# A change to a kernel

A Trainium2 kernel in Tile. Each change is traced through the code before it is run; then its result is given, and at the end why.

## The inputs

From the reference program:

~~~python
D_MODEL = 1024
BATCH = 1
SEQ = 512
DEPTH = 1
CHUNK = 64
M_HEADS = 4
M_HEAD_DIM = 256
M_WIDTH = M_HEADS * M_HEAD_DIM
SB_HEADS = 8
SB_HEAD_DIM = 128
SB_WIDTH = SB_HEADS * SB_HEAD_DIM
CONV_WIDTH = 4
Q_BLOCK = 128
N_BRANCH = 2
EPS = 1e-6
SPLIT_SIZES = (M_WIDTH, M_WIDTH, M_WIDTH,
               M_HEADS, M_HEADS,
               M_WIDTH, M_WIDTH,
               SB_WIDTH, SB_WIDTH, SB_WIDTH,
               SB_WIDTH,
               N_BRANCH * D_MODEL)
IN_COLS = 5 * M_WIDTH + 2 * M_HEADS + 4 * SB_WIDTH + N_BRANCH * D_MODEL
kernel_name = "hybrid_mlstm_stickbreaking_gated_merge"
_drawn_inputs = setup_inputs
def setup_inputs(seed: int = 0) -> dict:
    key = jax.random.key(seed)
    ks = jax.random.split(key, 13)
    f32 = jnp.float32
    x = jax.random.normal(ks[0], (BATCH, SEQ, D_MODEL), f32)
    norm_w = 1.0 + 0.02 * jax.random.normal(ks[1], (D_MODEL,), f32)
    w_in = jax.random.normal(ks[2], (D_MODEL, IN_COLS), f32) * D_MODEL ** -0.5
    b_in = 0.02 * jax.random.normal(ks[3], (IN_COLS,), f32)
    f_start = 3 * M_WIDTH + M_HEADS
    b_in = b_in.at[f_start:f_start + M_HEADS].add(jnp.linspace(3.0, 6.0, M_HEADS, dtype=f32))
    conv_w = jax.random.normal(ks[4], (CONV_WIDTH, 2 * M_WIDTH), f32) * CONV_WIDTH ** -0.5
    conv_b = 0.02 * jax.random.normal(ks[5], (2 * M_WIDTH,), f32)
    mlstm_norm_w = 1.0 + 0.02 * jax.random.normal(ks[6], (M_WIDTH,), f32)
    sb_q_norm_w = 1.0 + 0.02 * jax.random.normal(ks[7], (SB_HEAD_DIM,), f32)
    sb_k_norm_w = 1.0 + 0.02 * jax.random.normal(ks[8], (SB_HEAD_DIM,), f32)
    w_proj_m = jax.random.normal(ks[9], (M_WIDTH, D_MODEL), f32) * M_WIDTH ** -0.5
    w_proj_s = jax.random.normal(ks[10], (SB_WIDTH, D_MODEL), f32) * SB_WIDTH ** -0.5
    w_out = jax.random.normal(ks[11], (D_MODEL, D_MODEL), f32) * D_MODEL ** -0.5
    return {"x": x, "norm_w": norm_w, "w_in": w_in, "b_in": b_in,
            "conv_w": conv_w, "conv_b": conv_b, "mlstm_norm_w": mlstm_norm_w,
            "sb_q_norm_w": sb_q_norm_w, "sb_k_norm_w": sb_k_norm_w,
            "w_proj_m": w_proj_m, "w_proj_s": w_proj_s, "w_out": w_out}
def setup_inputs(seed=0):
    import zlib
    import numpy as np
    out = dict(_drawn_inputs(seed))
    spreads = {}
    factors = {'norm_w': 5.746,
     'conv_b': 8.0,
     'mlstm_norm_w': 8.0,
     'sb_q_norm_w': 8.0,
     'sb_k_norm_w': 8.0}
    for name, (base, spread) in spreads.items():
        noise = np.random.default_rng([zlib.crc32(name.encode()), seed]).standard_normal(out[name].shape)
        drawn = base * np.exp(spread * noise) if base else spread * noise
        out[name] = __import__('jax').numpy.asarray(drawn.astype(out[name].dtype))
    for name, factor in factors.items():
        out[name] = (out[name] * factor).astype(out[name].dtype)
    return out
~~~

## The kernel

This version passes the check below. Parts that the changes do not touch are left out, as marked.

~~~python
from contextlib import ExitStack
import concourse.bass as bass
import concourse.tile as tile
from concourse import mybir
from concourse._compat import with_exitstack
from concourse.masks import make_identity
F32 = mybir.dt.float32
FR = mybir.dt.float32r
BF = mybir.dt.bfloat16
AF = mybir.ActivationFunctionType
OP = mybir.AluOpType
D = 1024
T = 512
KT = 8
TB = 4
NQK = 18
EPS = 1e-6
C_MQ, C_MK, C_MV, C_MI, C_MF, C_MO, C_MZ = 0, 1024, 2048, 3072, 3076, 3080, 4104
C_SQ, C_SK, C_SV, C_SZ, C_GM, C_GS = 5128, 6152, 7176, 8200, 9224, 10248
SB_START = [10, 13, 16, 19, 31, 33, 36, 39]
M_START = [52, 56, 70, 76]
GATES_PREP, GATES_START = 3, 4
TURNED = {("q", 0), ("q", 1), ("k", 1)}
REST = {11, 16, 20, 23, 24, 32, 44, 64}
AHEAD, LOADS = 2, 4
@with_exitstack
def tile_hybrid_layer(
    ctx: ExitStack,
    tc: tile.TileContext,
    x: bass.AP,
    norm_w: bass.AP,
    w_in: bass.AP,
    b_in: bass.AP,
    conv_w: bass.AP,
    conv_b: bass.AP,
    mlstm_norm_w: bass.AP,
    sb_q_norm_w: bass.AP,
    sb_k_norm_w: bass.AP,
    w_proj_m: bass.AP,
    w_proj_s: bass.AP,
    w_out: bass.AP,
    out: bass.AP,
):
    nc = tc.nc
    xf = x.flatten_outer_dims()
    of = out.flatten_outer_dims()
    def pool(name, bufs=1, **k):
        return ctx.enter_context(tc.tile_pool(name=name, bufs=bufs, **k))
    cst = pool("cst")
    hp = pool("hp")
    sp = pool("sp")
    mp = pool("mp")
    tiny = pool("tiny", 4)
    psd = pool("psd", 4, space=bass.MemoryType.PSUM)
    psa = pool("psa", 4, space=bass.MemoryType.PSUM)
    ctx.enter_context(tc.manual_schedule())
    BUFS = {"stg": 3, "wh": 3, "wl": 3, "tmp": 2, "acc": 1, "om": 3, "P5": 2, "A": 4,
            "qk": 9, "vh": 5, "vl": 5, "y": 16, "brow": 1}
    MISC = {"om", "tmp", "acc", "brow", "stg"}
    def blk(tag, dt=F32, shape=(512,), name=None, p=128):
        where = mp if tag in MISC else sp
        return where.tile([p] + list(shape), dt, name=name or tag, tag=tag, bufs=BUFS[tag])
    def two(tag, dt=F32, name=None):
        t = blk(tag, dt, (2, 512), name=name)
        return t[:, 0, :], t[:, 1, :]
    def dense_ps():
        return psd.tile([128, 512], F32, name="dps", tag="dps")
    def att_ps():
        return psa.tile([128, 512], F32, name="aps", tag="aps")
    def mm3(ps, ah, al, bh, bl, first, last):
        nc.tensor.matmul(ps, ah, bh, start=first, stop=False)
        nc.tensor.matmul(ps, ah, bl, start=False, stop=False)
        nc.tensor.matmul(ps, al, bh, start=False, stop=last)
    def split(src, hi, lo):
        nc.scalar.activation(hi, src, AF.Copy)
        nc.vector.tensor_tensor(lo, src, hi.bitcast(F32), op=OP.subtract)
    class Unit:
        def __init__(self, src, c0, rows=None):
            if rows is None:
                self.ap = src[:, c0:c0 + 128].rearrange("(k p) c -> p k c", p=128)
                self.shape = [KT, 128]
            else:
                self.ap = src[rows:rows + 256, c0:c0 + 512].rearrange("(k p) c -> p k c", p=128)
                self.shape = [2, 512]
            self.slow = None
            self.heavy = False
            self.by_dma = False
        def load(self, tag="stg"):
            self.st = blk(tag, shape=self.shape)
            nc.sync.dma_start(self.st, self.ap)
        def split(self):
            self.wh = blk("wh", FR, self.shape)
            self.wl = blk("wl", FR, self.shape)
            if self.by_dma:
                nc.scalar.activation(self.wh, self.st, AF.Copy)
                nc.scalar.activation(self.wl, self.st, AF.Copy, scale=-1.0)
                nc.gpsimd.dma_start(out=self.wl, in_=self.st, accum_op=OP.add)
            else:
                split(self.st, self.wh, self.wl)
    units = []
    def chan_group(src, c0, n, mov, evac, slow=None):
        for ct in range(n // 128):
            u = Unit(src, c0 + 128 * ct)
            def mm(half, u=u, ct=ct):
                if half == 0:
                    u.ps = dense_ps()
                for k in range(4 * half, 4 * half + 4):
                    mh, ml = mov(k)
                    mm3(u.ps, u.wh[:, k, :], u.wl[:, k, :], mh, ml, k == 0, k == KT - 1)
            u.mm = mm
            u.evac = lambda u=u, ct=ct: evac(ct, u.ps)
            u.slow = slow
            units.append(u)
    def tok_group(src, c0, sta, evac, first=False, b0=None, row=None):
        ps = [None] * TB
        n0 = len(units)
        def evacs(ps):
            rest = None
            for tb in range(TB):
                then = evac(tb, ps[tb])
                if rest:
                    rest()
                rest = then
            if rest:
                rest()
        if row is not None:
            later.setdefault(n0 + (0 if first else 2), []).append(lambda: row.append(bias_row(b0)))
        if first:
            for tb in range(TB):
                u = Unit(src, c0, 256 * tb)
                u.evac = lambda tb=tb: evac(tb, f_ps[tb])
                units.append(u)
            return
        for g in range(4):
            u = Unit(src, c0, 256 * g)
            def mm(half, u=u, g=g):
                for tb in (2 * half, 2 * half + 1):
                    if g == 0:
                        ps[tb] = dense_ps()
                    for i in range(2):
                        k = 2 * g + i
                        sh, sl = sta(k, tb)
                        mm3(ps[tb], sh, sl, u.wh[:, i, :], u.wl[:, i, :], k == 0, k == KT - 1)
            u.mm = mm
            u.heavy = g == 3
            u.evac = (lambda: evacs(ps)) if g == 3 else (lambda: None)
            units.append(u)
    def h_mov(k):
        return hh[:, k, :], hl[:, k, :]
    def h_sta(k, tb):
        ts = slice(tb * 128, (tb + 1) * 128)
        return hh[:, k, ts], hl[:, k, ts]
    later = {}
    now = [0]
    def defer(n, fn):
        later.setdefault(now[0] + n, []).append(fn)
    x_t = []
    def load_x(tb):
        xt = sp.tile([128, D], F32, name="x", tag="A", bufs=4)
        n = D // 2 if tb == 0 else D
        for c in range(0, D, n):
            nc.sync.dma_start(xt[:, c:c + n], xf[tb * 128:(tb + 1) * 128, c:c + n])
        x_t.append(xt)
    load_x(0)
    v_rows = blk("y", shape=(128,), p=98, name="v_rows")
    b_rows = blk("y", shape=(128,), p=56, name="b_rows")
    def rows(dst, lo, src, n):
        nc.sync.dma_start(dst[lo:lo + n, :], src.rearrange("(r p) -> r p", p=128))
    rows(v_rows, 0, norm_w, 8)
    ident = cst.tile([128, 128], F32, name="ident")
    make_identity(nc, ident)
    mhalf = cst.tile([128, 8], F32, name="mhalf")
    nc.gpsimd.memset(mhalf, -0.5)
    vec = cst.tile([128, 98], F32, name="vec")
    bvec = cst.tile([128, 56], F32, name="bvec")
    qkw = cst.tile([128, 1], F32, name="qkw")
    gbias = cst.tile([36, 1], F32, name="gbias")
    nw_t = cst.tile([128, 8], F32, name="nw_t")
    def norm_vec():
        vp = att_ps()
        nc.tensor.transpose(vp[:, 0:8], v_rows[0:8, :], ident[0:8, 0:8])
        nc.vector.tensor_copy(nw_t, vp[:, 0:8])
    def load_vecs():
        for j in range(4):
            rows(v_rows, 8 + 16 * j, conv_w[j], 16)
        rows(v_rows, 72, conv_b, 16)
        rows(v_rows, 88, mlstm_norm_w, 8)
        rows(v_rows, 96, sb_q_norm_w, 1)
        rows(v_rows, 97, sb_k_norm_w, 1)
        rows(b_rows, 0, b_in[0:2048], 16)
        rows(b_rows, 16, b_in[C_MO:C_MO + 2048], 16)
        rows(b_rows, 32, b_in[C_SZ:C_SZ + 3072], 24)
        nc.gpsimd.memset(gbias, 0.0)
        nc.sync.dma_start(gbias[0:4, :], b_in[C_MI:C_MI + 4].rearrange("(p o) -> p o", o=1))
        nc.sync.dma_start(gbias[32:36, :], b_in[C_MF:C_MF + 4].rearrange("(p o) -> p o", o=1))
    def turn_vecs():
        vp = att_ps()
        nc.tensor.transpose(vp[:, 0:98], v_rows, ident[0:98, 0:98])
        nc.tensor.transpose(vp[:, 98:154], b_rows, ident[0:56, 0:56])
        nc.vector.tensor_copy(vec, vp[:, 0:98])
        nc.vector.tensor_copy(bvec, vp[:, 98:154])
        nc.vector.scalar_tensor_tensor(qkw, vec[:, 96:97], 128 ** -0.5, vec[:, 97:98],
                                       op0=OP.mult, op1=OP.mult)
    def cw(j, ct):
        return vec[:, 8 + 16 * j + ct:9 + 16 * j + ct]
    def cb(ct):
        return vec[:, 72 + ct:73 + ct]
    def mnw(ct):
        return vec[:, 88 + ct:89 + ct]
    def bias(ct):
        return bvec[:, ct:ct + 1]
    hh = hp.tile([128, KT, T], FR, name="hh", tag="hh")
    hl = hp.tile([128, KT, T], FR, name="hl", tag="hl")
    def rstd(dst, ssq, n, eps):
        nc.gpsimd.tensor_scalar(dst, ssq, 1.0 / n, eps, op0=OP.mult, op1=OP.add)
        nc.gpsimd.tensor_tensor(dst, dst, mhalf[:, 0:dst.shape[1]], op=OP.pow)
    def x_scale(tb):
        xs = tiny.tile([128, 4], F32, name="xs", bufs=2)
        ssq, r = xs[:, 0:2], xs[:, 2:3]
        xn = x_t[tb]
        junk = blk("om", BF, (D,), name="junk")
        if tb == 0:
            for i in range(2):
                c = slice(i * D // 2, (i + 1) * D // 2)
                nc.scalar.activation(junk[:, c], xn[:, c], AF.Square, accum_out=ssq[:, i:i + 1])
            nc.gpsimd.tensor_tensor(ssq[:, 0:1], ssq[:, 0:1], ssq[:, 1:2], op=OP.add)
        else:
            nc.scalar.activation(junk, xn, AF.Square, accum_out=ssq[:, 0:1])
        rstd(r, ssq[:, 0:1], D, EPS)
        nc.vector.tensor_scalar(xn, xn, r, None, op0=OP.mult)
    def x_turn(tb):
        ts = slice(tb * 128, (tb + 1) * 128)
        xn = x_t[tb]
        for g in range(2):
            ks = slice(4 * g, 4 * g + 4)
            tp = att_ps()
            for j in range(4):
                kt = g * 4 + j
                nc.tensor.transpose(tp[:, j * 128:(j + 1) * 128], xn[:, kt * 128:(kt + 1) * 128], ident)
            dh = hh[:, ks, ts]
            nc.vector.tensor_tensor(dh, tp.rearrange("p (k t) -> p k t", k=4),
                                    nw_t[:, ks].unsqueeze(2).to_broadcast([128, 4, 128]), op=OP.mult)
            for j in range(4):
                k = 4 * g + j
                nc.vector.scalar_tensor_tensor(hl[:, k, ts], tp[:, j * 128:(j + 1) * 128], nw_t[:, k:k + 1],
                                               hh[:, k, ts].bitcast(F32), op0=OP.mult, op1=OP.subtract)
    def bias_row(c0):
        b = blk("brow")
        nc.sync.dma_start(b, bass.AP(tensor=b_in.tensor, offset=b_in.offset + c0, ap=[[0, 128], [1, 512]]))
        return b
    y_s = [None] * 8
    y_m = [None] * 8
    done = set()
    class SbSet:
        def __init__(self, s):
            self.s = s
            self.raw = {"q": [], "k": []}
            self.r = []
            self.v = []
            self.tz = {"q": [], "k": []}
        def z_group(self):
            def evac(ct, ps):
                sg = blk("tmp")
                b = bias(32 + 4 * self.s + ct)
                nc.scalar.activation(sg, ps, AF.Sigmoid, bias=b)
                t = blk("y", name="ys")
                nc.vector.scalar_tensor_tensor(t, ps, b, sg, op0=OP.add, op1=OP.mult)
                y_s[4 * self.s + ct] = t
            chan_group(w_in, C_SZ + 512 * self.s, 512, h_mov, evac)
        def qk_group(self, name, c0):
            row = []
            half = []
            def evac(tb, ps):
                if tb % 2 == 0:
                    half.extend(two("qk", name=name + "raw"))
                t = half[tb]
                nc.vector.tensor_tensor(t, ps, row[0], op=OP.add)
                self.raw[name].append(t)
                def norm():
                    ssq = tiny.tile([128, 4], F32, name="ssq", bufs=2)
                    rr = tiny.tile([128, 8], F32, name="r" + name, bufs=8 if name == "q" else 4)
                    r = rr[:, 0:4]
                    junk = blk("acc", BF, (128,), name="sqj")
                    for h in range(4):
                        nc.scalar.activation(junk, t[:, h * 128:(h + 1) * 128], AF.Square,
                                             accum_out=ssq[:, h:h + 1])
                    rstd(r, ssq, 128, EPS)
                    if name == "q":
                        rn = rr[:, 4:8]
                        nc.gpsimd.tensor_scalar(rn, r, -1.0, None, op0=OP.mult)
                        self.r.append((r, rn))
                        if (name, self.s) in TURNED and tb == TB - 1:
                            defer(1, lambda: self.turn(name, 0))
                    else:
                        def scale():
                            for h in range(4):
                                hs = slice(h * 128, (h + 1) * 128)
                                nc.vector.tensor_scalar(t[:, hs], t[:, hs], r[:, h:h + 1], None, op0=OP.mult)
                            if tb == TB - 1:
                                if (name, self.s) in TURNED:
                                    self.turn(name, 0)
                                else:
                                    done.add(("k", self.s))
                        defer(1, scale)
                if tb < 2 or name == "q" and self.s == 0:
                    norm()
                else:
                    defer(1, norm)
            tok_group(w_in, c0 + 512 * self.s, h_sta, evac, name == "q" and self.s == 0, c0 + 512 * self.s, row)
        def turn(self, name, g):
            ty = sp.tile([128, 8, TB, 32], F32, name="ty", tag="A", bufs=4)
            for tb in range(TB):
                nc.vector.transpose(ty[:, :, tb, :],
                                    self.raw[name][tb][:, 256 * g:256 * g + 256].rearrange("p (x j) -> p x j", j=32))
            def move():
                tz = blk("qk", F32, (2, 4, 128), name="tz")
                self.tz[name].append(tz)
                src = ty.rearrange("p (h b) i j -> p b h (i j)", h=2)
                for b in range(4):
                    for a in range(4):
                        q = nc.gpsimd if self.s and a % 2 else nc.sync
                        q.dma_start(tz[32 * b:32 * b + 32, :, a, :], src[32 * a:32 * a + 32, b])
            defer(1, move)
            if g == 0:
                defer(1 if name == "k" else 2, lambda: self.turn(name, 1))
            elif name == "k":
                defer(3, lambda: done.add(("k", self.s)))
        def v_group(self):
            row = []
            def evac(tb, ps):
                t = blk("tmp")
                nc.vector.tensor_tensor(t, ps, row[0], op=OP.add)
                vh = blk("vh", FR, (576,))[:, 0:512]
                vl = blk("vl", FR)
                nc.scalar.activation(vh, t, AF.Copy)
                self.v.append((vh, vl))
                if tb == TB - 1:
                    done.add(("v", self.s))
                return lambda: nc.vector.tensor_tensor(vl, t, vh.bitcast(F32), op=OP.subtract)
            tok_group(w_in, C_SV + 512 * self.s, h_sta, evac, False, C_SV + 512 * self.s, row)
        def head(self, h):
            hs = slice(h * 128, (h + 1) * 128)
            tr = []
            for name in ("q", "k"):
                th, tl = own = two("qk", FR, name=name + "tt")
                if (name, self.s) in TURNED:
                    tp = self.tz[name][h // 2][:, h % 2].rearrange("p a (i j) -> p i a j", j=32)
                    th, tl = [x.rearrange("p (i a j) -> p i a j", a=4, j=32) for x in own]
                    if name == "q" and h % 2 == 0:
                        z = self.tz[name][h // 2]
                        nc.vector.tensor_scalar(z, z, qkw, None, op0=OP.mult)
                else:
                    tp = att_ps()
                    for tb in range(TB):
                        nc.tensor.transpose(tp[:, tb * 128:(tb + 1) * 128], self.raw[name][tb][:, hs], ident)
                if name == "q" and not (name, self.s) in TURNED:
                    nc.scalar.activation(th, tp, AF.Copy, scale=qkw)
                    nc.vector.scalar_tensor_tensor(tl, tp, qkw, th.bitcast(F32), op0=OP.mult, op1=OP.subtract)
                else:
                    split(tp, th, tl)
                tr.append(own)
            yield
            (qh, ql), (kh, kl) = tr
            a_all = sp.tile([128, 1280], F32, name="a_all", tag="A", bufs=4)
            a_t = [a_all[:, 64 * i * (i + 1):64 * (i + 1) * (i + 2)] for i in range(TB)]
            def score(i, zp):
                n = (i + 1) * 128
                ts = slice(i * 128, n)
                mm3(zp, qh[:, ts], ql[:, ts], kh[:, 0:n], kl[:, 0:n], True, True)
            def weigh(i, zp):
                n = (i + 1) * 128
                ts = slice(i * 128, n)
                r, rn = self.r[i]
                om = blk("om", shape=(516,))
                be = a_t[i]
                nc.scalar.activation(om[:, 0:n], zp, AF.Sigmoid, scale=rn[:, h:h + 1])
                nc.gpsimd.memset(om[:, n:n + 1], 1.0)
                nc.gpsimd.affine_select(out=om[:, ts], in_=om[:, ts], compare_op=OP.is_gt, fill=1.0,
                                        base=0, channel_multiplier=1, pattern=[[-1, 128]])
                nc.scalar.activation(be, zp, AF.Sigmoid, scale=r[:, h:h + 1])
                nc.gpsimd.affine_select(out=be[:, ts], in_=be[:, ts], compare_op=OP.is_gt, fill=0.0,
                                        base=0, channel_multiplier=1, pattern=[[-1, 128]])
                back = om[:, 0:n][:, ::-1]
                nc.vector.tensor_tensor_scan(back, back, back, 1.0, op0=OP.mult, op1=OP.bypass)
                nc.vector.tensor_tensor(be, be, om[:, 1:n + 1], op=OP.mult)
            z3, z01 = att_ps(), att_ps()
            score(3, z3)
            score(0, z01[:, 0:128])
            score(1, z01[:, 128:384])
            weigh(3, z3)
            weigh(0, z01[:, 0:128])
            yield
            slot = {}
            for j in range(TB):
                for i in range(j, TB):
                    slot[i, j] = len(slot)
            ay = sp.tile([128, 4, 10, 32], F32, name="ay", tag="A", bufs=4)
            def blocks(i):
                for j in range(i + 1):
                    nc.vector.transpose(ay[:, :, slot[i, j], :],
                                        a_t[i][:, j * 128:(j + 1) * 128].rearrange("p (a j) -> p a j", j=32))
            z2 = att_ps()
            score(2, z2[:, 0:384])
            blocks(3)
            blocks(0)
            weigh(1, z01[:, 128:384])
            weigh(2, z2[:, 0:384])
            yield
            for i in (1, 2):
                blocks(i)
            yield
            az = sp.tile([128, 4, 10, 32], F32, name="az", tag="P5", bufs=2)
            for b in range(4):
                for a in range(4):
                    nc.sync.dma_start(az[32 * a:32 * a + 32, b, :, :], ay[32 * b:32 * b + 32, a, :, :])
                if b == 1:
                    yield
            yield
            yield
            while not ("v", self.s) in done:
                yield
            a_parts = {}
            def turn(js):
                n0, n1 = slot[js[0], js[0]], slot[TB - 1, js[-1]] + 1
                at = (n1 - n0) * 128
                ah, al = blk("y", FR, name="ath"), blk("y", FR, name="atl")
                split(az[:, :, n0:n1, :].rearrange("p b i j -> p i b j"),
                      *[x[:, 0:at].rearrange("p (i b j) -> p i b j", b=4, j=32) for x in (ah, al)])
                for j in js:
                    o, n = (slot[j, j] - n0) * 128, T - j * 128
                    a_parts[j] = ah[:, o:o + n], al[:, o:o + n]
            turn((0,))
            turn((1,))
            yield
            op = att_ps()
            def apply(j):
                vh, vl = self.v[j]
                mm3(op[:, j * 128:], vh[:, hs], vl[:, hs], *a_parts[j], j == 0, j == TB - 1)
            apply(0)
            apply(1)
            turn((2, 3))
            yield
            apply(2)
            apply(3)
            y = y_s[4 * self.s + h]
            nc.vector.tensor_tensor(y, op, y, op=OP.mult)
    NH = 4
    sel = cst.tile([128, NH, 128], FR, name="sel")
    rb2 = cst.tile([128, T], FR, name="rb2")
    c_lag = [cst.tile([128, TB, NH], F32, name=f"c_lag{k}") for k in range(TB)]
    em = cst.tile([128, TB, NH], F32, name="em")
    gst = blk("y", shape=(KT, 8), name="gst")
    wg_t = []
    def gates_fill():
        wg = blk("P5", FR, (KT, 128), name="wg")
        nc.gpsimd.memset(wg.bitcast(F32), 0.0)
        sel32 = blk("y", shape=(NH, 128), name="sel32", p=36)
        nc.gpsimd.memset(sel32, 1.0)
        for r in (slice(0, 4), slice(32, 36)):
            nc.gpsimd.affine_select(out=sel32[r], in_=sel32[r], compare_op=OP.is_equal, fill=0.0, base=0,
                                    channel_multiplier=1, pattern=[[-1, 4], [0, 128]])
        nc.gpsimd.memset(sel.bitcast(F32), 0.0)
        nc.gpsimd.memset(rb2.bitcast(F32), 0.0)
        wg_t.extend([wg, sel32])
    def gates_prep():
        wg, sel32 = wg_t
        for c in range(2):
            src = gst[:, :, 4 * c:4 * c + 4]
            nc.vector.tensor_copy(wg[:, :, 32 * c:32 * c + 4], src)
            nc.vector.tensor_tensor(wg[:, :, 64 + 32 * c:68 + 32 * c], src,
                                    wg[:, :, 32 * c:32 * c + 4].bitcast(F32), op=OP.subtract)
        nc.vector.tensor_copy(sel[0:4], sel32[0:4])
        nc.vector.tensor_copy(sel[32:36], sel32[32:36])
    def gates():
        def row(name, p=4):
            return blk("y", name=name, p=p)
        wg = wg_t[0]
        ps = att_ps()
        for k in range(KT):
            nc.tensor.matmul(ps, wg[:, k, :], hh[:, k, :], start=k == 0, stop=False)
            nc.tensor.matmul(ps, wg[:, k, :], hl[:, k, :], start=False, stop=k == KT - 1)
        g1 = row("g1", 36)
        nc.scalar.activation(g1, ps[64:100, :], AF.Copy)
        g2 = row("g2", 36)
        nc.vector.scalar_tensor_tensor(g2, ps[0:36, :], gbias, g1, op0=OP.add, op1=OP.add)
        gi = g2[0:4, :]
        yield
        fp = att_ps()
        for j in range(TB):
            nc.tensor.transpose(fp[:, 4 * j:4 * j + 4], g2[32:36, j * 128:(j + 1) * 128], ident[32:36, 32:36])
        def col(name):
            return tiny.tile([128, 16], F32, name=name, bufs=1)
        f, u, w, p = col("gf"), col("gu"), col("gw"), col("gp")
        nc.vector.tensor_copy(f, fp[:, 0:16])
        nc.scalar.activation(u, f, AF.Abs)
        nc.scalar.activation(u, u, AF.Exp, scale=-1.0)
        nc.scalar.activation(w, u, AF.Sigmoid)
        yield
        nc.vector.tensor_scalar(w, u, 2.0, None, op0=OP.add)
        nc.vector.reciprocal(w, w)
        nc.vector.tensor_tensor(u, u, w, op=OP.mult)
        nc.vector.tensor_tensor(w, u, u, op=OP.mult)
        nc.vector.tensor_scalar(p, w, 2.0 / 17, 2.0 / 15, op0=OP.mult, op1=OP.add)
        for c in (13, 11, 9, 7, 5, 3, 1):
            nc.vector.tensor_tensor(p, p, w, op=OP.mult)
            nc.vector.tensor_scalar(p, p, 2.0 / c, None, op0=OP.add)
        nc.vector.tensor_tensor(u, u, p, op=OP.mult)
        nc.vector.scalar_tensor_tensor(f, f, 0.0, u, op0=OP.min, op1=OP.subtract)
        yield
        lp = att_ps()
        for j in range(TB):
            nc.tensor.transpose(lp[0:4, j * 128:(j + 1) * 128], f[:, 4 * j:4 * j + 4], ident)
        f = row("gl")
        nc.vector.tensor_copy(f, lp[0:4, :])
        yield
        m = row("gm")
        nc.vector.tensor_tensor_scan(m, f, gi, 0.0, op0=OP.add, op1=OP.max)
        msk = row("gk")
        nc.vector.memset(msk, 1.0)
        nc.vector.memset(msk.rearrange("p (b t) -> p b t", b=TB)[:, :, 0:1], 0.0)
        b = row("gp")
        nc.vector.tensor_tensor_scan(b, msk, f, 0.0, op0=OP.mult, op1=OP.add)
        yield
        rb = row("gu")
        nc.vector.tensor_tensor(rb, b, m, op=OP.subtract)
        nc.vector.tensor_copy(rb2[0:4], rb)
        nc.vector.tensor_tensor(rb2[32:36], rb, rb2[0:4].bitcast(F32), op=OP.subtract)
        c = row("gw")
        nc.vector.tensor_tensor(c, gi, b, op=OP.subtract)
        ones4 = row("ones4")
        bend = ones4[:, 128:144].rearrange("p (x h) -> p x h", h=NH)
        ones4 = ones4[:, 0:128]
        for h in range(NH):
            nc.vector.tensor_scalar(bend[:, :, h:h + 1],
                                    b.rearrange("p (x t) -> p x t", x=TB)[:, :, 127:128],
                                    ident[0:4, h:h + 1], None, op0=OP.mult)
        nc.vector.memset(ones4, 1.0)
        yield
        tp = att_ps()
        for j in range(TB):
            js = slice(j * 128, (j + 1) * 128)
            nc.tensor.transpose(tp[:, 4 * j:4 * j + 4], c[:, js], ident[0:4, 0:4])
            nc.tensor.transpose(tp[:, 16 + 4 * j:20 + 4 * j], m[:, js], ident[0:4, 0:4])
        bb = att_ps()
        nc.tensor.matmul(bb[:, 0:16], ones4, bend.rearrange("p x h -> p (x h)"), start=True, stop=True)
        nc.vector.tensor_copy(c_lag[0], tp[:, 0:16].rearrange("p (j h) -> p j h", h=NH))
        nc.vector.tensor_copy(em, tp[:, 16:32].rearrange("p (j h) -> p j h", h=NH))
        bs = cst.tile([128, TB, NH], F32, name="bs")
        nc.vector.tensor_copy(bs, bb[:, 0:16].rearrange("p (j h) -> p j h", h=NH))
        for k in range(1, TB):
            n = TB - k
            nc.vector.tensor_tensor(c_lag[k][:, 0:n, :], c_lag[k - 1][:, 0:n, :],
                                    bs[:, k - 1:k - 1 + n, :], op=OP.add)
    P_OFF = [0, 512, 896, 1152]
    class MPair:
        def __init__(self, p):
            self.p = p
            self.prev = lambda: None
            self.tr = {"q": [], "k": []}
            self.v = []
        def o_group(self):
            def evac(ct, ps):
                t = blk("y", name="ym")
                nc.scalar.activation(t, ps, AF.Sigmoid, bias=bias(16 + 4 * self.p + ct))
                y_m[4 * self.p + ct] = t
            chan_group(w_in, C_MO + 512 * self.p, 512, h_mov, evac)
        def z_group(self):
            def evac(ct, ps):
                sg = blk("tmp")
                b = bias(24 + 4 * self.p + ct)
                y = y_m[4 * self.p + ct]
                nc.scalar.activation(sg, ps, AF.Sigmoid, bias=b)
                nc.vector.scalar_tensor_tensor(sg, ps, b, sg, op0=OP.add, op1=OP.mult)
                nc.vector.scalar_tensor_tensor(y, sg, mnw(4 * self.p + ct), y, op0=OP.mult, op1=OP.mult)
            chan_group(w_in, C_MZ + 512 * self.p, 512, h_mov, evac)
        def qk_group(self, name, c0, o):
            def evac(ct, ps):
                ch = o + 4 * self.p + ct
                t = blk("tmp")
                nc.scalar.activation(t, ps, AF.Identity, bias=bias(ch))
                self.prev()
                acc = blk("acc")
                nc.vector.tensor_scalar(acc, t, cw(3, ch), cb(ch), op0=OP.mult, op1=OP.add)
                for j in (1, 2, 3):
                    nc.vector.scalar_tensor_tensor(acc[:, j:], t[:, 0:T - j], cw(3 - j, ch), acc[:, j:],
                                                   op0=OP.mult, op1=OP.add)
                self.prev()
                nc.scalar.activation(t, acc, AF.Sigmoid)
                def mult():
                    nc.vector.scalar_tensor_tensor(t, acc, 1.0 if name == "q" else 0.0625, t,
                                                   op0=OP.mult, op1=OP.mult)
                    def high():
                        th, tl = two("qk", FR, name="m%st" % name)
                        nc.scalar.activation(th, t, AF.Copy)
                        self.tr[name].append((th, tl))
                        def low():
                            nc.vector.tensor_tensor(tl, t, th.bitcast(F32), op=OP.subtract)
                            if ct == 3:
                                done.add(("m" + name, self.p))
                        self.prev = low
                    self.prev = high
                self.prev = mult
                if ct == 3 and name == "k":
                    def flush():
                        for _ in range(3):
                            self.prev()
                        self.prev = lambda: None
                    defer(1, flush)
            chan_group(w_in, c0 + 512 * self.p, 512, h_mov, evac, lambda: self.prev())
        def v_group(self):
            row = []
            def evac(tb, ps):
                t = blk("tmp", shape=(2, 256))
                nc.vector.tensor_tensor(t, ps.rearrange("p (h e) -> p h e", h=2),
                                        row[0].rearrange("p (h e) -> p h e", h=2), op=OP.add)
                vh = blk("vh", FR, (576,))
                vl = blk("vl", FR, (2, 256))
                nc.gpsimd.memset(vh[:, 256:258].bitcast(F32), 1.0)
                dh = vh[:, 0:516].rearrange("p (h e) -> p h e", h=2)[:, :, 0:256]
                nc.scalar.activation(dh, t, AF.Copy)
                self.v.append((vh, vl))
                return lambda: nc.vector.tensor_tensor(vl, t, dh.bitcast(F32), op=OP.subtract)
            tok_group(w_in, C_MV + 512 * self.p, h_sta, evac, False, C_MV + 512 * self.p, row)
        def head(self, h):
            hd = 2 * self.p + h
            qt = self.tr["q"][2 * h:2 * h + 2]
            kt = self.tr["k"][2 * h:2 * h + 2]
            rp = att_ps()
            nc.tensor.matmul(rp, sel[:, hd, :], rb2, start=True, stop=True)
            rbc = blk("om", shape=(516,))
            nc.vector.tensor_copy(rbc[:, 0:T], rp)
            w_all = blk("P5", shape=(1280,), name="w_all")
            for j in range(TB):
                lo = j * 128
                w = w_all[:, P_OFF[j]:P_OFF[j] + T - lo]
                nc.gpsimd.affine_select(out=w[:, 0:128], in_=rbc[:, lo:lo + 128], compare_op=OP.is_ge,
                                        fill=-1e30, base=0, channel_multiplier=-1, pattern=[[1, 128]])
            yield
            if hd == 0:
                nc.scalar.activation(em, em, AF.Exp, scale=-1.0)
            for j in range(TB):
                lo = j * 128
                w = w_all[:, P_OFF[j]:P_OFF[j] + T - lo]
                for i in range(j, TB):
                    s = slice((i - j) * 128, (i - j + 1) * 128)
                    src = w[:, s] if i == j else rbc[:, i * 128:(i + 1) * 128]
                    nc.scalar.activation(w[:, s], src, AF.Exp, bias=c_lag[i - j][:, j, hd:hd + 1])
            yield
            p_all = [sp.tile([128, 1280], FR, name="p_all", tag="A", bufs=4) for _ in range(2)]
            pp = {}
# ... lines 651 to 666 left out
            score((0,))
            yield
            score((1,))
            score((2, 3))
            yield
            hns = blk("P5", shape=(TB, 256), name="hns")
            def num(i):
# ... lines 674 to 683 left out
                st = tiny.tile([128, 4], F32, name="hst", bufs=3)
# ... lines 685 to 689 left out
                rstd(r, ssq, 256, EPS)
                nc.gpsimd.tensor_tensor(r, r, dn, op=OP.mult)
                return lambda: nc.scalar.activation(hn, sum_v, AF.Copy, scale=r)
            ht = sp.tile([128, 8, TB, 32], F32, name="ht", tag="A", bufs=4)
            def turn(i):
                nc.vector.transpose(ht[:, :, i, :], hns[:, i, :].rearrange("p (x j) -> p x j", j=32))
            scale = [num(0), num(1)]
            for i in (2, 3):
                yield
                for fn in scale:
                    fn()
# ... lines 701 to 703 left out
                scale = [num(i)]
            yield
            scale[0]()
            turn(2)
            yield
            turn(3)
            yield
            hz = sp.tile([128, 2, T], F32, name="hz", tag="A", bufs=4)
            src = ht.rearrange("p (d a) i j -> p a d (i j)", d=2)
            for a in range(4):
                for b in range(4):
                    nc.sync.dma_start(hz[32 * a:32 * a + 32, :, 128 * b:128 * b + 128],
                                      src[32 * b:32 * b + 32, a])
            yield
            yield
            for d in range(2):
                y = y_m[2 * hd + d].rearrange("p (i b j) -> p i b j", i=TB, b=4)
# ... lines 721 to 742 left out
    def gs_tile(ct):
        if ct < 4:
            tag = ("brow", "om", "om", "acc")[ct]
            gs_t.append(blk(tag, shape=(516 if tag == "om" else 512,), name="gs")[:, 0:512])
        elif ct % 2 == 0:
            gs_t.extend(two("qk", name="gs"))
        return gs_t[ct]
    def gm_tile(ct):
        if ct % 2 == 0:
            gm_t.extend(two("qk", name="gm"))
        return gm_t[ct]
    def gate_group(c0, o, tile_of):
        def evac(ct, ps):
            nc.scalar.activation(tile_of(ct), ps, AF.Sigmoid, bias=bias(o + ct))
        chan_group(w_in, c0, D, h_mov, evac)
# ... lines 758 to 762 left out
    def split_y(src, dst, k):
        th, tl = dst[k]
        split(src[k], th, tl)
    def y_early(k):
        def run():
            ysp[k] = (blk(*(("vl", FR) if k == 4 else ("vh", FR, (576,))), name="ysh")[:, 0:512],
                      blk(*(("vl", FR) if k < 4 else ("vh", FR, (576,))), name="ysl")[:, 0:512])
            split_y(y_s, ysp, k)
        return run
    def y_big():
        big["h"] = hp.tile([128, 8, T], FR, name="yh", tag="hh")
        big["l"] = hp.tile([128, 8, T], FR, name="yl", tag="hl")
    def y_late(src, dst, k, at):
        def run():
            if not big:
                y_big()
            dst[k] = big["h"][:, at, :], big["l"][:, at, :]
            split_y(src, dst, k)
        return run
    def y_own(k):
        def run():
            ymp[k] = blk("y", FR, name="ymh"), blk("y", FR, name="yml")
            split_y(y_m, ymp, k)
        return run
    def ps_evac(ct, ps):
        nc.vector.tensor_tensor(gs_t[ct], ps, gs_t[ct], op=OP.mult)
# ... lines 789 to 815 left out
    def s_turn(which, j):
        if not s_t:
            s_t[12] = hp.tile([128, 8, T], FR, name="s12", tag="hh")
            s_t[34] = hp.tile([128, 8, T], FR, name="s34", tag="hl")
        split(gs_t[4 + j] if which == 12 else gm_t[j], s_t[which][:, j, :], s_t[which][:, 4 + j, :])
    def w_load(name, g, tag):
        r, c = {"B11": (0, 0), "B12": (0, 512), "B21": (512, 0), "B22": (512, 512)}[name]
        where = mp if tag == "stg" else sp
        t = where.tile([128, 2, 512], F32, name=name, tag=tag, bufs=BUFS[tag])
        nc.sync.dma_start(t, w_out[r + 256 * g:r + 256 * g + 256, c:c + 512].rearrange("(k p) c -> p k c", p=128))
        raw[name, g] = t
    def slab(name, g, i):
        x = raw[name, g]
        return x[i] if isinstance(x, list) else x[:, i, :]
    def t3(g):
        d = raw["T3", g] = raw["B12", g]
        nc.vector.tensor_tensor(d, raw["B22", g], d, op=OP.subtract)
    def t2(g):
        raw["T2", g] = [blk("vl", name="t2") for _ in range(2)]
        for i in range(2):
            nc.vector.tensor_tensor(raw["T2", g][i], raw["T3", g][:, i, :], raw["B11", g][:, i, :], op=OP.add)
    def t1(g):
        raw["T1", g] = [blk("vh", shape=(576,), name="t1")[:, 0:512] for _ in range(2)]
        for i in range(2):
            nc.vector.tensor_tensor(raw["T1", g][i], raw["B22", g][:, i, :], raw["T2", g][i], op=OP.subtract)
    def t4(g):
        d = raw["T4", g] = raw["B21", g]
        for i in range(2):
            nc.vector.tensor_tensor(d[:, i, :], d[:, i, :], raw["T2", g][i], op=OP.subtract)
    def a_sta(k0, t0):
        return lambda k, tb: [m[:, t0 + 128 * tb:t0 + 128 * tb + 128] for m in merged[k0 + k]]
    def s_sta(which):
        o = 256 * ((which - 1) % 2)
        def sta(k, tb):
            c = slice(o + 128 * tb, o + 128 * tb + 128)
            t = s_t[12 if which <= 2 else 34]
            return t[:, k, c], t[:, 4 + k, c]
        return sta
    xr = {}
    def load_xr(first):
        for n, (g, tb) in enumerate([(0, 0), (0, 1), (1, 0), (1, 1), (1, 2), (1, 3), (0, 2), (0, 3)]):
            if n // 2 != first:
                continue
            tag = ["om", "om", "om", "acc", "tmp", "tmp", "brow", "vh"][n]
            t = blk(tag, shape=({"om": 516, "vh": 576}.get(tag, 512),), name="xr")[:, 0:512]
            nc.sync.dma_start(t, xf[tb * 128:(tb + 1) * 128, g * 512:(g + 1) * 512])
            xr[g, tb] = t
    bank = {}
    class Product:
        def __init__(self, p, sta, name, g, ps, tag=None, evac=None):
            self.p, self.sta, self.name, self.g, self.ps, self.tag = p, sta, name, g, ps, tag
            self.slow = None
            self.heavy = False
            self.evac = evac if g else lambda: None
        def load(self):
            if self.tag:
                w_load(self.name, self.g, self.tag)
        def split(self):
            self.wh = blk("wh", FR, (2, 512))
            self.wl = blk("wl", FR, (2, 512))
            x = raw[self.name, self.g]
            if isinstance(x, list):
                for i in range(2):
                    split(x[i], self.wh[:, i, :], self.wl[:, i, :])
            else:
                split(x, self.wh, self.wl)
        def mm(self, tb):
            if self.g == 0:
                bank[self.p, tb] = self.ps()
            for i in range(2):
                k = 2 * self.g + i
                sh, sl = self.sta(k, tb)
                mm3(bank[self.p, tb], sh, sl, self.wh[:, i, :], self.wl[:, i, :], k == 0, k == 3)
    def add(g, tb, src, store=False, n=512):
        t = xr[g, tb]
        for c in range(0, 512, n):
            nc.vector.tensor_tensor(t[:, c:c + n], src[:, c:c + n], t[:, c:c + n], op=OP.add)
            if store:
                (nc.scalar if c else nc.sync).dma_start(
                    of[tb * 128:(tb + 1) * 128, g * 512 + c:g * 512 + c + n], t[:, c:c + n])
    def add_dma(g, tb, src):
        nc.gpsimd.dma_start(out=xr[g, tb], in_=src, accum_op=OP.add)
    u = []
    def p1():
        uu = blk("stg", shape=(2, 512), name="u")
        for tb in range(2):
            u.append(uu[:, tb, :])
            nc.scalar.activation(u[tb], bank[1, tb], AF.Copy)
            add_dma(0, tb, u[tb])
    def p2():
        for tb in range(2):
            add(0, tb, bank[2, tb], True)
    def p6():
        for tb in range(2):
            nc.vector.tensor_tensor(u[tb], u[tb], bank[6, tb], op=OP.add)
            add_dma(1, tb, u[tb])
    def p5():
        for tb in range(2):
            add(1, 2 + tb, bank[5, tb])
        for tb in range(2):
            add(1, tb, bank[5, tb])
    def p7():
        for tb in range(2):
            nc.vector.tensor_tensor(u[tb], u[tb], bank[7, tb], op=OP.add)
            add_dma(0, 2 + tb, u[tb])
        for tb in range(2):
            add(1, 2 + tb, u[tb], True)
    def p4():
        for tb in range(2):
            add(0, 2 + tb, bank[4, tb], True)
    def p3():
        for tb in range(2):
            add(1, tb, bank[3, tb], True, n=256 if tb else 512)
# ... lines 929 to 938 left out
    def at(c, fn, *a):
        later.setdefault(n_proj + c, []).append(lambda: fn(*a))
# ... lines 941 to 954 left out
    def first_split(i, low=None):
        u = units[i]
        his = two("qk", FR, name="fh")
        for j in range(2):
            hi, lo = his[j], blk("y", FR, name="fl")
            nc.scalar.activation(hi, u.st[:, j, :], AF.Copy)
            (low or nc.vector).tensor_tensor(lo, u.st[:, j, :], hi.bitcast(F32), op=OP.subtract)
            f_w.append((hi, lo))
# ... lines 963 to 968 left out
    load_x(3)
    nc.sync.dma_start(gst, w_in[:, C_MI:C_MI + 8].rearrange("(k p) c -> p k c", p=128))
    load_vecs()
    idle = two("qk", FR, name="idle")[0]
    nc.vector.memset(idle.bitcast(F32), 0.0)
    wp = dense_ps()
    def warm(n):
        for _ in range(n):
            nc.tensor.matmul(wp, idle[:, 0:128], idle, start=True, stop=True)
# ... lines 978 to 982 left out
    x_turn(0)
    first_split(1, nc.gpsimd)
    x_scale(1)
    first_split(2)
    first_split(3, nc.gpsimd)
    f_ps = []
    def first_mm(tb):
        def mm(half):
            if half == 0:
                f_ps.append(dense_ps())
            for k in range(4 * half, 4 * half + 4):
                sh, sl = h_sta(k, tb)
                wh, wl = f_w[k]
                nc.tensor.matmul(f_ps[tb], sh, wh, start=k == 0, stop=False)
                nc.tensor.matmul(f_ps[tb], sl, wh, start=False, stop=False)
                nc.tensor.matmul(f_ps[tb], sh, wl, start=False, stop=k == KT - 1)
        return mm
# ... lines 1000 to 1005 left out
    for s in (0, 1):
        for h in range(4):
            pend.append((SB_START[4 * s + h], 1,
                         lambda s=s: ("k", s) in done, lambda s=s, h=h: sets[s].head(h)))
    for p in (0, 1):
# ... lines 1011 to 1020 left out
    N = len(units)
    count = {"loaded": 4, "ready": 4}
    def fetch(n):
        while count["loaded"] < min(N, n):
            units[count["loaded"]].load()
            count["loaded"] += 1
    def ahead(c):
        while count["ready"] < min(N, c + AHEAD + 1):
            fetch(count["ready"] + 1)
            units[count["ready"]].split()
            count["ready"] += 1
        fetch(c + LOADS + 1)
    for c in range(N):
        now[0] = c
        if 0 < c < TB:
            ahead(c)
        if c and units[c - 1].slow:
            units[c - 1].slow()
            ahead(c)
# ... lines 1040 to 1059 left out
        for e in list(pend):
            if c >= e[0] and e[2]():
                pend.remove(e)
                g = e[3]()
# ... lines 1064 to 1069 left out
    units[N - 1].evac()
    assert not act and not pend and not later, (act, pend, later)
_INS = ["x", "norm_w", "w_in", "b_in", "conv_w", "conv_b", "mlstm_norm_w",
        "sb_q_norm_w", "sb_k_norm_w", "w_proj_m", "w_proj_s", "w_out"]
_OUTS = [((1, 512, 1024), "float32")]
def kernel(**inputs):
# ... lines 1076 to 1082 left out
    for name in _INS:
        a = _np.ascontiguousarray(inputs[name])
        arrays[f"in_{name}_dram"] = a
        args.append(nc.dram_tensor(f"in_{name}_dram", a.shape, _mybir.dt.from_np(a.dtype), kind="ExternalInput").ap())
    for i, (shape, dtype) in enumerate(_OUTS):
        dt = _mybir.dt.from_np(_np.dtype(dtype))
        args.append(nc.dram_tensor(f"out_{i}_dram", shape, dt, kind="ExternalOutput").ap())
# ... lines 1090 to 1094 left out
~~~

## The check

Each version is built for the chip and then run in the instruction-level simulator with its race detector on. The run must end, and the outputs must be finite and agree with the reference within bounds. A version can fail by a data race, a semaphore race, a deadlock, NaN or inf, wrong values, a read of memory that it has not written, or a refusal by the build. The simulator fills memory that was never written with NaN and refuses most reads of bytes that still belong to an earlier tile. Tile gives a tile its slot at its first write; tiles of one tag take their slots in the order in which the code first writes them, while other ready work may be reordered; a deadlock over slots is found when the kernel is built. The race detector takes semaphore waits and drains, with what follows from them, as order. Queue order serves between TensorE's matmuls and transposes, except in the row-tile case below; on another engine it does not order a compute instruction's write after an earlier compute instruction's read, whatever the distance. It also counts as data races, when nothing orders them, two engines on one PSUM bank and 32-partition quadrant, reads included; two matmuls from different row tiles of one tiling mode into one bank and quadrant; and two Pool instructions in which different Q7 cores both read or both write the same 16 partitions, the cores being counted from each operand's start partition. A wait on an engine's compute instruction covers its earlier compute instructions. Most reads of SBUF or PSUM bytes last written under another tensor's name are refused, padding included.

## Change 1, to the kernel above

~~~diff
--- before.py
+++ after.py
@@ -17,7 +17,7 @@
 EPS = 1e-6
 C_MQ, C_MK, C_MV, C_MI, C_MF, C_MO, C_MZ = 0, 1024, 2048, 3072, 3076, 3080, 4104
 C_SQ, C_SK, C_SV, C_SZ, C_GM, C_GS = 5128, 6152, 7176, 8200, 9224, 10248
-SB_START = [10, 13, 16, 19, 31, 33, 36, 39]
+SB_START = [10, 13, 16, 19, 30, 33, 35, 38]
 M_START = [52, 56, 70, 76]
 GATES_PREP, GATES_START = 3, 4
 TURNED = {("q", 0), ("q", 1), ("k", 1)}
@@ -412,7 +412,8 @@
             az = sp.tile([128, 4, 10, 32], F32, name="az", tag="P5", bufs=2)
             for b in range(4):
                 for a in range(4):
-                    nc.sync.dma_start(az[32 * a:32 * a + 32, b, :, :], ay[32 * b:32 * b + 32, a, :, :])
+                    q = nc.gpsimd if self.s else nc.sync
+                    q.dma_start(az[32 * a:32 * a + 32, b, :, :], ay[32 * b:32 * b + 32, a, :, :])
                 if b == 1:
                     yield
             yield
@@ -432,6 +433,8 @@
             turn((0,))
             turn((1,))
             yield
+            if self.s and h >= 2:
+                yield
             op = att_ps()
             def apply(j):
                 vh, vl = self.v[j]
@@ -440,8 +443,11 @@
             apply(1)
             turn((2, 3))
             yield
+            if self.s and h >= 2:
+                yield
             apply(2)
             apply(3)
+            yield
             y = y_s[4 * self.s + h]
             nc.vector.tensor_tensor(y, op, y, op=OP.mult)
     NH = 4
~~~

### Trace

1. The diff, in order.
- `SB_START` changes for set 1, from 31, 33, 36, 39 to 30, 33, 35, 38.
- The `az` DMAs (tag `P5`, 2 slots) go from the sync queue to gpsimd when `self.s` is 1.
- A yield is added before `op = att_ps()` for set 1, h >= 2.
- A second such yield is added between `turn((2, 3))` and `apply(2)`. It spans tag `y` (16 slots) and `vh`/`vl` (5 slots).
- A yield is added in all eight heads between `apply(3)` and the multiply that reads `op` (tag `aps`, 4 banks).

2. Steps of a head, numbered by yields: n0 q/k, n1 scores, n2 `z2` and `ay`, n3 blocks, n4 and n5 `az`, n6 empty, n7 `turn((0,))` and `turn((1,))`. Previously n8 held apply 0, 1 and turn (2, 3), and n9 held apply 2, 3 and the multiply. For set 1, h >= 2 it is now n9 apply and turn, n11 apply, n12 multiply. Other heads multiply at n10. The stepping loop, with its use of `REST`, is left out; one step per unit is taken.

3. Is the DMA move legal? Source and destination are both F32 in SBUF, so gpsimd may issue it. The partition step stays in dim 0. The Trainium skill says DMAs issued from different engines have no completion order between them; the split reads `az` through Tile's own semaphores. Closed.

4. Does starting at 30 read early? Each head needs `("k", s) in done`, set three units after `self.turn(name, 1)`, whose moves come one unit after it. An early number only makes the head wait. Closed.

5. Can `P5` run out? Head 0 takes `az` at 34 and last reads it at n8 = 38. Head 1 holds it from 37 to 41. Head 2 takes it at 39, after head 0's release. Head 3 takes it at 42, after head 1's release. Two slots hold.

6. Tag `A`: at 36 head 1 finishes `a_all` (n3) and keeps `ay`; head 2 takes `a_all` at 36 and `ay` at 37; head 0's `ay` is last read at 35. No more than four. Closed.

7. PSUM: `op` of head 2 lives from 44 to 47 and of head 3 from 47 to 50. Even beside a neighbour's `z3`, `z01` or `z2` in set 0 (head starts 3 apart), three of four banks are used. The `op` read precedes its release. Closed.

8. `vh`/`vl`: head 3 now applies at 49 rather than 48. A token group evacuates after its fourth unit. With groups of four, the next evacuation after 48 is at 52. Closed under that grouping.

9. Tag `y`, 16 slots. Each `turn` takes two, `ah` and `al`: four tiles at n7, and two more at n8 (n9 for the slow heads) once `apply(0)` and `apply(1)` have been issued. Before the change, with one step per unit, head 2 (start 36) finished at 45 and head 3 (start 39) turned at 46, so these two held at most four turn tiles together. Now head 2 (start 35) holds `turn((2, 3))` from 44 to n11 = 46. Head 3 (start 38) reaches n7 at 45 and asks for four. The peak is six. A rest unit that skips every active head keeps this overlap.

10. How many other `y` tiles live at 45? All eight `y_s` tiles (`name="ys"`) wait for the projection. `o_group` adds four `ym` tiles per pair. The printed unit order is incomplete. Set groups take 32 units, one M pair takes 20, and `M_START` begins at 52, which fits pair 0 at units 32 to 51. Its v evacuation must be at 52 because of the five `vh` slots, and `o_group` precedes `z_group`. With q and k in the remaining groups, `o_group` is most naturally evacuated before 45. That gives 8 + 4 = 12, and the old peak 12 + 4 = 16 fits exactly. The new peak is 12 + 6 = 18.

11. Can it drain? Head 3's `turn((0,))` takes the last two slots. `turn((1,))` then makes its first write through `nc.scalar.activation(hi, src, AF.Copy)` and needs a slot from head 2's `apply(2)`/`apply(3)`, written one unit later. The order is manual. In between, PE runs dense products whose weight splits sit behind that activation in ScalarE's strict FIFO queue. ScalarE waits for PE and PE for ScalarE: a cycle.

12. The late multiply is one to three steps later. Set 1's last is at 50, well before the projections, so values should hold. Queues, `A`, `P5` and PSUM close. The `y` overlap is the fault met first, a slot deadlock expected at the build. It rests on pair 0's four `ym` tiles being live by then, which the omitted order leaves likely but unproved.

Verdict before the run: it deadlocks (chance of passing: 27 in 100).

### Result

The version passed the check. It also gave the right result on a Trainium2 chip.

## Why change 1 passed

A near version deadlocked:

~~~text
DeadlockException: Deadlock detected!
Tile az_2829 (needed by I-2830, InstDMACopy from kernel.py::416) is waiting for a slot of tag 'P5' of pool 'sp' (bufs=2); all of that tag's slots are held by az_2574, az_2661.
Tile stg_2944 (needed by I-2945, InstDMACopy from kernel.py::90) is waiting for a slot of tag 'stg' (without tag= or offset=, a tile's tag is its name) of pool 'mp' (bufs=3); all of that tag's slots are held by stg_2726, stg_2806, stg_2888.
If the tiles on a line above must be live at the same time, raise bufs= for their tag or give some of them another tag.
  line 1096, in kernel: with _tile.TileContext(nc) as tc:
~~~

From that version to this one:

~~~diff
--- before.py
+++ after.py
@@ -18,5 +18,5 @@
 C_MQ, C_MK, C_MV, C_MI, C_MF, C_MO, C_MZ = 0, 1024, 2048, 3072, 3076, 3080, 4104
 C_SQ, C_SK, C_SV, C_SZ, C_GM, C_GS = 5128, 6152, 7176, 8200, 9224, 10248
-SB_START = [10, 13, 16, 19, 30, 32, 34, 36]
+SB_START = [10, 13, 16, 19, 30, 33, 35, 38]
 M_START = [52, 56, 70, 76]
 GATES_PREP, GATES_START = 3, 4
@@ -434,5 +434,5 @@
             turn((1,))
             yield
-            if self.s:
+            if self.s and h >= 2:
                 yield
             op = att_ps()
@@ -444,5 +444,5 @@
             turn((2, 3))
             yield
-            if self.s:
+            if self.s and h >= 2:
                 yield
             apply(2)
~~~

The place most exposed is tag `P5`, `bufs=2`. A set 1 head first writes `az` four steps after its start. Its last read is the split in `turn((2, 3))`, eight steps after the start for heads 0 and 1, nine for heads 2 and 3.

With one step per unit, starts 30, 33, 35, 38 give holds 34–38, 37–41, 39–44 and 42–47. Head 2 writes after head 0's last read, and head 3 after head 1's. Two slots suffice.

The near version starts at 30, 32, 34, 36, and its first `if self.s:` yield delays every head's `turn((2, 3))` to step nine: 34–39, 36–41, then head 2 at 38. That is a third `az` while two are held, which matches the message's `az_2829`, `az_2574` and `az_2661`; the message does not number the heads. The release is emitted after the waiting DMA. Likely the wait closes because that DMA sits on the gpsimd queue ahead of later `affine_select` work, stalling the engines behind it; the message prints only the `stg` wait as a further victim. The wider starts and `h >= 2` on that first yield prevent this. The second yield follows the last `az` read and does not lengthen the hold.

The deciding rule, two slots held until their last reads, comes from the code and the message.

The trace in hindsight. Step 10 filled the omitted unit order with a guess, and step 11 was built on it. Step 5 had already closed the real risk.

Step 9's overlap is real in code order: with one step per unit, head 2's two `turn((2, 3))` tiles coexist with head 3's four from `turn((0,))` and `turn((1,))`, six in all at 45. Step 10 then took `o_group` as "most naturally evacuated before 45" and fixed 12 other `y` tiles. No printed line gives that order: `M_START` at 52 constrains q, k and v, while a head uses `y_m` only near its end, so `o_group` could come later. "Fits exactly" was fitted to the assumption, not a count.

Step 11 turned this into a certain cycle, though step 12 called it unproved. Its link from PE to ScalarE was also unsupported: with `AHEAD = 2`, `ahead(c)` readies the weights through unit c + 2, so the dense products up to head 2's `apply(2)` one unit later need not wait for splits behind head 3's activation. The printed code supported a possible squeeze, not a forecast of a deadlock. The passing version has the six-tile overlap but not the alleged deadlock; how many `ym` tiles are live at 45 is shown by no run.

To carry over. When a change moves start steps or adds yields in pipelined heads, list each scarce tag's first-write and last-read step per head, as for `P5` here. Do not fill an unprinted unit order with a guess to reach a slot total.
